# A change to a kernel

A Trainium2 kernel in raw Bass. Each change is traced through the code before it is run; then its result is given, and at the end why.

## The inputs

From the reference program:

~~~python
D_MODEL = 1024
BATCH = 1
SEQ = 256
DEPTH = 2
N_MIXERS = 2
MLA_HEADS = 8
MLA_Q_RANK = 384
MLA_KV_RANK = 256
MLA_NOPE_DIM = 128
MLA_ROPE_DIM = 64
MLA_V_DIM = 128
ROPE_THETA = 10000.0
MOBA_HEADS = 8
MOBA_HEAD_DIM = D_MODEL // MOBA_HEADS
MOBA_BLOCK = 256
MOBA_TOP_K = 3
REL_BUCKETS = 32
REL_MAX_DISTANCE = 1024
D_FF = 4 * D_MODEL
Q_BLOCK = 128
RMS_EPS = 1e-6
N_MLA_LAYERS = (DEPTH + 1) // 2
N_MOBA_LAYERS = DEPTH // 2
DEPTH_2 = 1
GRID_W = 64
CTX_LEN = 256
EPS = 1e-6
NA_HEADS = 8
HEAD_DIM = 64
NA_WIDTH = NA_HEADS * HEAD_DIM
NA_ROWS = 8
NA_COLS = 16
SSD_HEADS = 8
SSD_HEAD_DIM = 64
SSD_WIDTH = SSD_HEADS * SSD_HEAD_DIM
SSD_GROUPS = 2
SSD_STATE = 128
SSD_CONV = 3
SSD_CHUNK = 128
GN = SSD_GROUPS * SSD_STATE
XBC_WIDTH = SSD_WIDTH + 2 * GN
MIX_WIDTH = NA_WIDTH + SSD_WIDTH
IN_WIDTH = 3 * NA_WIDTH + SSD_WIDTH + XBC_WIDTH + 2 * SSD_HEADS
D_FF_2 = 2816
FFN_CONV = 3
_drawn_inputs = setup_inputs
def setup_inputs(seed=0):
    out = dict(first_inputs(seed))
    for name, value in second_inputs(seed + 1).items():
        if name != "x":
            out[name + "_2"] = value
    return out
def setup_inputs(seed=0):
    import zlib
    import numpy as np
    out = dict(_drawn_inputs(seed))
    spreads = {}
    factors = {'mla_q_a_norm': 5.154,
     'mla_kv_a_norm': 3.461,
     'mla_q_nope_norm': 5.835,
     'mla_q_rope_norm': 8.0,
     'mla_k_nope_norm': 7.248,
     'mla_k_rope_norm': 8.0,
     'moba_q_norm': 8.0,
     'moba_k_norm': 8.0,
     'ctx_2': 5.284,
     'ada_b_2': 4.563,
     'norm1_w_2': 3.671,
     'rpb_2': 8.0,
     'ssd_conv_b_2': 57.518,
     'a_log_2': 3.469,
     'ssd_d_2': 64.0,
     'ssd_norm_w_2': 5.502,
     'norm2_w_2': 3.37,
     'ffn_conv_b_2': 35.345}
    for name, (base, spread) in spreads.items():
        noise = np.random.default_rng([zlib.crc32(name.encode()), seed]).standard_normal(out[name].shape)
        drawn = base * np.exp(spread * noise) if base else spread * noise
        out[name] = __import__('jax').numpy.asarray(drawn.astype(out[name].dtype))
    for name, factor in factors.items():
        out[name] = (out[name] * factor).astype(out[name].dtype)
    return out
~~~

## The kernel

This version passes the check below. Parts that the changes do not touch are left out, as marked.

~~~python
import math
from contextlib import ExitStack
import numpy as np
import concourse.bass as bass
from concourse import mybir
F32 = mybir.dt.float32
F32R = mybir.dt.float32r
I32 = mybir.dt.int32
ALU = mybir.AluOpType
ACT = mybir.ActivationFunctionType
AX = mybir.AxisListType
P = 128
T = 256
D = 1024
KD = D // P
EPS = 1e-6
H = 8
# ... lines 18 to 20 left out
NA = 512
# ... lines 22 to 30 left out
CONSTS = dict(ident=128, inv_freq=32, upto=256, since=256, after=128, before=128, ones=128, causal=384, grid=128)
# ... lines 32 to 34 left out
    at, out = 0, {}
# ... lines 36 to 45 left out
def alternate(steps):
    seq = [(0, 0), (0, 1), (1, 0)]
    for s in range(1, steps):
        seq += [(0, s + 1)] if s + 1 < steps else []
        seq.append((1, s))
# ... lines 51 to 55 left out
def plan():
    small, at = {}, 0
# ... lines 58 to 62 left out
    for name, n, units, group in GEMMS:
        first_chunk[name], first_unit[name] = chunk, unit
        if name in MLPS:
            for is_down, step in alternate(n // 2):
                if not is_down:
                    released.append(("gemm", unit + step + 1))
                elif step < n // 2 - 1:
                    down += 1
                    released.append(("down", down))
                else:
                    released.append(("small", small[MLPS[name]] + 4))
        else:
            per = units * group // max(n, 1)
            for j in range(n):
                if name == "out" and j:
                    released.append(("down", down + 1) if j == 1 else ("gemm", unit + 2 * (j - 1)))
                    down += j == 1
                elif (j + 1) % group:
                    down += 1
                    released.append(("down", down))
                else:
                    released.append(("gemm", unit + per * (j // group + 1)))
# ... lines 85 to 96 left out
    plan_, at = {}, 0
# ... lines 98 to 103 left out
ADA = ada_schedule(0, 10, 8), ada_schedule(10, 24, 8)
GC, GU, RELEASED, SU = plan()
ROOTS = [(0, 2), (2, 4), (4, 8), (24, 40), (8, 24), (40, 48), (48, 56), (0, 2), (0, 2), (8, 24), (24, 40), (0, 2), (0, 2), (0, 2), (0, 2), (0, 2), (0, 1), (1, 2)]
HI0 = dict(m0=0, h1=4, m1=8, hc=12, hx=16, yT=20, m2=22)
LO = dict(m0=4, h1=24, m1=28, hc=48, hx=52, m2=56)
LO0 = dict(mlp0=4, mlp1=28, glu=56)
HID0 = dict(mlp0=0, mlp1=16, glu=32)
RAW = ("h0", "m0", "h1", "m1")
def causal_order():
    seq = [("S", 0), ("S", 1), ("S", 2)]
    for h in range(H):
        seq.append(("P", h))
        if h + 3 < H:
            seq.append(("S", h + 3))
        seq.append(("O", h))
    seq[-3:-1] = [("P", H - 1), ("O", H - 2)]
    return seq, {x: n for n, x in enumerate(seq)}
DECAY = (1, 2, 4, 5, 7, 8, 10, 11)
SEGMENTS = [("G", 0), ("G", 1), ("K", 1), ("F", 0), ("G", 2), ("G", 3), ("F", 1), ("G", 4), ("G", 5), ("F", 2), ("G", 6),
            ("G", 7), ("F", 3)]
SEGMENT_STEP = {("K", 1): 1, **{("G", h): DECAY[h] - 2 for h in range(1, H)}, **{("F", n): 3 * n + 1 for n in range(4)}}
def grid_order():
    first = [("S", 0), ("S", 1), ("G", 0), ("S", 2)]
    steps = []
    for i in range(2 * H):
        steps.append(("P", i))
        steps.extend(x for x in SEGMENTS if SEGMENT_STEP.get(x) == i)
        if i + 3 < 2 * H:
            steps.append(("S", i + 3))
        if i - 1 in DECAY:
# ... lines 134 to 139 stand in the diff
        if kind in ("S", "P", "T"):
            units[(kind, i)] = n
            n += 1
    return first, steps, units
def spread(ap, at, n):
    dims = [list(x) for x in ap.ap]
    dims.insert(1 + at, [0, n])
    return bass.AP(ap.tensor, ap.offset, dims)
def repeated(ap, at, n):
    return bass.AP(ap.tensor, ap.offset + at, [list(ap.ap[0]), [0, n]])
def program(nc, weights, x_in, ctx_in, cols_in, rows_in, consts_in, pos_col_in, t5_pos_in, t5_cols_in, rpb_in, c_dram,
            final_dram, t5_dram, out):
    with ExitStack() as stack:
        def sbuf(name, shape, dt=F32):
            return stack.enter_context(nc.sbuf_tensor(name, shape, dt))
        def sem(name):
            return stack.enter_context(nc.semaphore(name))
        raw = sbuf("raw", [P, 2, SLOT])
        split = sbuf("split", [P, 2, 2, SLOT], F32R)
        acts = sbuf("acts", [P, 2, 2, 2048], F32R)
        x = sbuf("x", [P, 2, D])
        work = sbuf("work", [P, 6144])
        bias = sbuf("bias", [P, 4096])
        gates = sbuf("gates", [P, 2, D])
        arena = sbuf("arena", [P, 14336])
        cols = sbuf("cols", [P, CA[None]])
        rows = sbuf("rows", [P, RA[None]])
        consts = sbuf("consts", [P, KA[None]])
        stat = sbuf("stat", [P, 384])
        half = sbuf("half", [P, 48])
# ... lines 170 to 193 left out
        att = work[:, 0:4096]
        xn = view(work, 4096, 2, D)
        ada_junk = view(arena, 4096, 2, D)
        c_rows = view(arena, 10240, 2, D)
        ident = const("ident")
        q0 = view(arena, 0, 2, H * 192)
        kv = view(arena, 3072, 2, H * 256)
        qnT = view(arena, 7168, H, T)
        knT = view(arena, 9216, H, T)
        qpT = view(arena, 11264, 4, T)
        kpT = view(arena, 12288, T), view(arena, 12800, T)
        kpe2 = view(arena, 12544, 2, 128)
        proj = view(arena, 7168, 2, 704)
        in_w = view(arena, 8576, KD * 384), view(arena, 8576 + KD * 384, KD * 320)
        uq_w = [view(arena, a, 3 * 512) for a in (3072, 4608, 8576)]
        cT = gates[:, :, :].rearrange("p a b -> p (a b)")[:, 0:1280]
        posb, t5d = bias[:, 3072:3520], bias[:, 3776:3808]
        qkv = view(arena, 0, 2, 3 * D)
        q1T = view(arena, 6144, H, T)
        k1T = view(arena, 8192, H, T)
        relu_t = view(arena, 0, 2, 512)
        square_t = view(arena, 1024, 2, 512)
        ctx = view(work, 0, 2, D)
        nqk = view(arena, 0, 2, 2 * NA)
        nv = view(arena, 2048, 2, NA)
        ncv = view(arena, 3072, 2, NA)
        sz = view(arena, 4096, 2, NA)
        nqT = view(arena, 5120, 4, T), view(arena, 8192, 4, T)
        nkT = view(arena, 6144, 4, 2 * T)
        BT = view(arena, 8192, 2, 2 * T)
        CT = view(arena, 9216, 2, T)
        xsr = view(arena, 9728, 2, NA)
        cxsr = view(arena, 10752, 2, NA)
        Bcr = view(arena, 11776, 2, 2, P)
# ... lines 228 to 233 stand in the diff
        xw = view(work, 2048, 2, 2, NA)
        yrow = view(work, 4096, 2, NA)
        h0T = view(work, 5120, 2, NA)
        gact = view(arena, 1024, 2, T)
        prod_t = view(arena, 2048, 2, T)
        final = arena[:, 8192:8192 + D]
        def raw_down(d):
            at = {KF2 - 2: 6144, KF2 - 1: 7168}.get(d, 4096 + D * (d % 2))
            return arena[:, at:at + D]
        def split_down(d):
            return {KF2 - 2: acts[:, 0, :, 0:1024], KF2 - 1: acts[:, 0, :, 1024:2048]}.get(d, acts[:, 1, :, 1024:2048])
        def t5_ind(b):
            return acts[:, b % 2, :, :].rearrange("p a b -> p (a b)")[:, 0:T5N]
        def t5_unit(b, j):
            return SU["t5" + "abcd"[b]] + j
        t5_rows = bias[:, 0:T5N]
        t5w = [acts[:, 0, 1, 1024 + 224 * k:1024 + 224 * (k + 1)] for k in range(2)]
        def grid_half(which, k):
            return which if k >= 4 else 1 - which
        def grid_pair(which, k, a, n):
            return act_pair(grid_half(which, k), k, a, n)
        def act_pair(which, k, a, n):
            return tuple(acts[:, which, p, k * T + a:k * T + a + n] for p in range(2))
        kpe_zeros = sem("rotary_key_zeros")
        x_in_sb, x0_sq = sem("x_loaded"), sem("x_in_squares")
        ident_in_sb, cols_in_sb = sem("identity_loaded"), sem("cols_loaded")
        front_w = [sem(f"front_weights_loaded{i}") for i in range(8)]
        ctx_in_sb = sem("ctx_loaded")
        params_in, consts_in_sb = sem("params_loaded"), sem("consts_loaded")
        zeros_ready = sem("zero_rows_ready")
        rpb_loaded = sem("rpb_loaded")
        w_loaded = [sem(f"w_loaded{i}") for i in range(2)]
        hi_ready, lo_ready = sem("w_hi_ready"), sem("w_lo_ready")
        gemm_ready, down_used = sem("gemm_ready"), sem("chunk_used")
        out_hi, hidden_hi, glu_taps = sem("head_out_hi_ready"), sem("hidden_hi_ready"), sem("glu_outer_taps")
        down_loaded = [sem(f"glu_down_loaded{i}") for i in range(4)]
        down_gated = sem("glu_down_gated")
        down_hi, down_lo, glu_used = sem("glu_down_hi"), sem("glu_down_lo"), sem("glu_down_used")
        act_hi, act_lo = sem("activation_hi_ready"), sem("activation_lo_ready")
        final_in, c_in = sem("final_loaded"), sem("c_rows_loaded")
        t5_pos_sb, t5_inds = sem("t5_params_loaded"), sem("t5_indicators")
        t5_stored = sem("t5_rows_stored")
        t5_bias_in = sem("t5_bias_loaded")
        gemm_free = [sem(f"gemm_free{i}") for i in range(4)]
        small_ready = sem("small_ready")
        small_free = [sem(f"small_free{i}") for i in range(4)]
        dve_step, pool_step = sem("dve_step"), sem("pool_step")
        normed = sem("rows_normed")
        x_normed = [sem(f"x_normed{t}") for t in range(2)]
        x_added, x_sq = sem("gated_product_added"), sem("x_squares_summed")
        latents_normed, heads_normed = sem("latents_normed"), sem("heads_normed")
        sq_ready, sq_used = sem("squares_ready"), sem("squares_used")
        angles, rotations = sem("angles_ready"), sem("rotations_ready")
        max_ready, exp_done, probs_ready = sem("max_ready"), sem("exp_done"), sem("probs_ready")
        silu_c, squared = sem("silu_c"), sem("relu_squared")
        ada_in = [sem(f"ada_in{i}") for i in range(2)]
        ada_used, mod_ready = sem("ada_used"), sem("modulation_ready")
        means_ready, roots_ready = sem("means_ready"), sem("roots_ready")
        conv_mid, conv_act = sem("conv_centre"), sem("conv_activated")
        sp_abs, sp_exp, sp_u, sp_ln = (sem("softplus_" + n) for n in ("abs", "exp", "one_plus", "ln"))
# ... lines 294 to 299 stand in the diff
        glu_mid, glu_act = sem("glu_centre"), sem("glu_activated")
        out_ready, stored = sem("out_ready"), sem("stored")
        def gbank(u):
            return ps[u % 4]
        def sbank(u):
            return ps[4 + u % 4]
        def gemm_out(eng, u, i=None):
            eng.wait_ge(gemm_ready, u + 1 if i is None else 4 * i + (u + 1))
        def gemm_gone(eng, u):
            eng.wait_ge(gemm_free[u % 4], u // 4 + 1)
        def small_out(eng, u):
            eng.wait_ge(small_ready, u + 1)
        def small_gone(eng, u):
            eng.wait_ge(small_free[u % 4], u // 4 + 1)
        class Steps:
            def __init__(self, eng, semaphore):
                self.eng, self.sem, self.n, self.turn = eng, semaphore, 0, 0
            def step(self, ins):
                ins.then_inc(self.sem, 1)
                self.n += 1
            def settle(self):
                self.eng.wait_ge(self.sem, self.n + self.turn)
            def enter(self, i, per, first=0):
                self.turn, self.per, self.before = per * i - per * first if first else per * i, per, self.n
            def leave(self, turns):
                assert self.n == self.before + self.per
                self.turn, self.n = 0, self.before + self.per * turns
        seq_c, unit_c = causal_order()
        first_w, steps_w, unit_w = grid_order()
        def window_unit(kind, i):
            return SU["na"] + unit_w[(kind, i)]
        seg_bank, y_banks, pair_bank = (gbank(GU["out"]), (gbank(GU["out"] + 1), gbank(GU["out"] + 2)),
                                        gbank(GU["out"] + 3))
        def segment_out(eng, kind, i):
            eng.wait_ge(seg_ready, SEGMENTS.index((kind, i)) + 1)
# ... lines 335 to 344 left out
        def quarters_of(n):
            return att[:, 2048 + 512 * n:2560 + 512 * n].rearrange("p (a b) -> p a b", a=4)
# ... lines 347 to 350 left out
        def value_of(name, n, a=0, m=2):
            at = (0 if name == "hx" else 2048) + 512 * n + T * a
            return att[:, at:at + T * m]
# ... lines 354 to 454 left out
        def _(pool):
# ... lines 456 to 473 left out
            for j in range(2):
                ada_load(j, att)
            roots(7, 8)
            for j in range(2, 10):
                pool.wait_ge(ada_used, j - 1)
                ada_load(j, att)
# ... lines 480 to 497 left out
        def _(pe):
# ... lines 499 to 512 left out
            def flip(u, pieces, large=False):
                (gemm_start if large else small_start)(u)
                for at, src in pieces:
                    k, m = src.shape[0], src.shape[1]
                    ins = pe.transpose((gbank if large else sbank)(u)[0:m, at:at + k], src, ident[0:k, 0:k])
# ... lines 518 to 524 left out
            def flip_x(name, units, n, small=False):
                half, t = n // 2, n % 2
                (small_gone if small else gemm_gone)(pe, units + n)
                flip(SU[name] + n, [(P * f, x[:, t, (4 * half + f) * P:(4 * half + f + 1) * P]) for f in range(4)])
            def rows_units(c, u, kts, width, piece, lhs, group=1, i=None, pitch=0, between=None):
                pieces = range(0, width, piece)
                for g in range(group):
                    weights_in(c + g, i, pitch)
                    w = slot(c + g, kts, width)
                    for m, a in enumerate(pieces):
# ... lines 535 to 548 left out
            def project_and_flip(name, attention, to):
# ... lines 550 to 555 left out
                rows_units(c + 2, u + 2, 4, 512, 512, rows_of(1), 2,
                           between=lambda: [flip_x(to, u, n) for n in range(2)])
                for n in (2, 3):
                    flip_x(to, u, n)
            def rows_of(which, kts=0):
                return [lambda k, t=t: act_pair(which, kts + k, t * P, P) for t in range(2)]
            def cols_unit(c, u, feats, which, i=None, pitch=0, of=act_pair):
                w = slot(c, KD, 256)
                gemm_start(u, i)
                for n, (f, wh) in enumerate(zip(feats, which)):
# ... lines 566 to 579 left out
            def mlp(name, norm, steps, tiles, turns, after=None, then=None):
                c0, u0, d0 = GC[name], GU[name], SU[MLPS[name]]
                seq = alternate(steps)
# ... lines 583 to 588 left out
                def down(n, s, i=None):
# ... lines 590 to 592 left out
                    for half_ in range(2):
                        for t in range(2):
                            for k in range(tiles):
                                kt = (s % 2) * 2 + k
                                ins = product(sbank(d0 + 2 * half_ + t)[:, :], act_pair(1, kt, t * P, P),
                                              tuple(p[:, k, 512 * half_:512 * half_ + 512] for p in w),
                                              i is None and s == 0 and k == 0,
                                              i is None and s == steps - 1 and k == tiles - 1)
                            if i is None and s == steps - 1:
# ... lines 602 to 605 left out
                    if i is not None or s < steps - 1:
# ... lines 607 to 633 left out
            def causal_attention(name, scores, value, count, beside):
                for kind, h in seq_c:
# ... lines 636 to 639 left out
                    elif kind == "P":
                        pe.wait_ge(probs_ready, count + h + 1)
                        pr = att[:, 1024 + 512 * (h % 2):1024 + 512 * (h % 2) + 384]
                        flip(u, [(0, pr[:, 256:384]), (P, pr[:, 0:128]), (2 * P, pr[:, 128:256])])
                    else:
                        small_gone(pe, SU[name] + unit_c[("P", h)])
                        small_start(u)
                        pt = att[:, 2048 + 1024 * (h % 2):2048 + 1024 * (h % 2) + 384]
# ... lines 648 to 667 left out
            def latents_flip(u, fs):
                flip(u, [(T * a + P * t, proj[:, t, f * P:(f + 1) * P]) for a, f in enumerate(fs) for t in range(2)])
# ... lines 670 to 732 left out
            def beside0(kind, h):
                if (kind, h) == ("S", 2):
                    ukv_products(1, 2)
                    for u in range(4, 6):
                        gemm_gone(pe, GU["mla_ukv"] + u)
                if (kind, h) == ("O", 0):
                    ukv_products(1, 3)
                if (kind, h) == ("O", 3):
                    for u in range(6, 8):
                        gemm_gone(pe, GU["mla_ukv"] + u)
# ... lines 743 to 760 left out
            def value_products(c, t):
# ... lines 762 to 772 left out
                elif t:
# ... lines 774 to 786 left out
            def beside1(kind, h):
                if (kind, h) == ("S", 2):
                    value_products(2, 1)
                    for u in range(8, 10):
                        gemm_gone(pe, GU["qkv"] + u)
                if (kind, h) in (("O", 0), ("O", 1)):
                    value_products(3, h)
                if (kind, h) == ("O", 3):
                    for u in range(10, 12):
                        gemm_gone(pe, GU["qkv"] + u)
# ... lines 797 to 806 left out
            def gate_rows(g):
                u = GU["gates"] + g
                gemm_start(u)
                for m in range(4):
                    ins = pe.matmul(gbank(u)[:, P * m:P * m + P], repeated(modr[:, :], 16 + 24 * (g // 2) + 4 * (g % 2) + m, P),
                                    ident, start=True, stop=True)
# ... lines 813 to 859 left out
            for j in range(2):
# ... lines 861 to 863 left out
                if j == 0:
                    gemm_gone(pe, GU["dt"])
                    small_start(SU["dtrow"])
                    for n in range(4):
                        ins = pe.transpose(sbank(SU["dtrow"])[:, 16 * n:16 * n + 16], cum[:, P * n:P * n + P],
                                           ident[0:16, 0:16])
# ... lines 870 to 886 left out
            def cumulative_columns():
# ... lines 888 to 890 left out
                for n in range(4):
                    ins = pe.transpose(sbank(u)[:, 16 * n:16 * n + 16], cum[:, P * n:P * n + P], ident[0:16, 0:16])
# ... lines 893 to 896 left out
                for n, (parts) in enumerate((
                        [("after", 0), ("ones", 1)], [("before", 0)], [("after", 1)], [("before", 1), ("ones", 0)])):
                    for m, (tri, t) in enumerate(parts):
                        ins = pe.matmul(b[:, 16 * n:16 * n + 16], const(tri), dA(2 + t), start=m == 0,
                                        stop=m == len(parts) - 1)
# ... lines 902 to 933 left out
            kc, ku = GC["k"], GU["k"]
            rows_units(kc, ku, KD, 256, 256, both[:2])
            flip(SU["brow"], [(P * (2 * t + g), BT[:, g, T + t * P:T + (t + 1) * P]) for t in range(2) for g in range(2)])
            cols_unit(kc, ku + 2, (0, 1), (1, 1), of=grid_pair)
# ... lines 938 to 945 left out
            rows_units(kc + 1, ku + 3, KD, 256, 256, both[:2])
            def segment_start(kind, i):
                n = SEGMENTS.index((kind, i))
                if n:
                    pe.wait_ge(seg_free, n)
                else:
                    gemm_gone(pe, ku + 2)
            def grid_work(kind, i):
                if kind == "S":
                    u = window_unit(kind, i)
                    h, t = i // 2, i % 2
                    if i == 8:
                        pe.wait_ge(seg_free, SEGMENTS.index(("K", 1)) + 1)
# ... lines 959 to 961 left out
                elif kind == "P":
                    pe.wait_ge(probs_ready, 2 * H + i + 1)
                    pr = att[:, 1024 + 512 * (i % 2):1536 + 512 * (i % 2)]
                    flip(window_unit(kind, i), [(P * k, pr[:, P * k:P * k + P]) for k in range(4)])
                elif kind == "O":
                    a = 64 * (i % 2)
                    for t in range(2):
                        small_gone(pe, window_unit("P", 2 * i + t))
                    if i == 0:
                        gemm_gone(pe, ku + 5)
                    elif i % 2 == 0:
                        pe.wait_ge(pair_free, i // 2)
                    pt = view(att, 2048 + 1024 * (i % 2), 4, T)
                    for k in range(4):
                        val = (nv if k < 2 else ncv)[:, k % 2, i * 64:(i + 1) * 64]
                        ins = pe.matmul(pair_bank[a:a + 64, 0:T], val, pt[:, k, :], start=k == 0, stop=k == 3)
                    if i % 2:
                        ins.then_inc(pair_ready, 1)
                elif kind == "G":
                    segment_start(kind, i)
                    for d in range(2):
                        ins = pe.matmul(seg_bank[:, d * T:(d + 1) * T], repeated(ident, 8 * d + i, P),
                                        cum_rows[:, d * T:(d + 1) * T], start=True, stop=True)
                    ins.then_inc(seg_ready, 1)
                elif kind == "K":
                    segment_start(kind, i)
                    pe.wait_ge(nqk_ready, 3)
                    for at, src_ in key_pieces(i):
                        ins = pe.transpose(seg_bank[:, at:at + P], src_, ident)
                    ins.then_inc(seg_ready, 1)
                elif kind == "F":
                    t, d = i // 2, i % 2
                    segment_start(kind, i)
                    for g in range(2):
# ... lines 996 to 1015 stand in the diff
            for u in range(GU["v"], GU["v"] + 4):
                gemm_gone(pe, u)
            for u in range(2):
                small_gone(pe, SU["xsrow"] + u)
            for d in range(2):
                small_gone(pe, SU["state"] + d)
            pe.wait_ge(zeros_ready, 3)
            for kind, i in first_w:
                grid_work(kind, i)
            cols_unit(kc + 1, ku + 5, (0, 1), (1, 1), of=grid_pair)
            for kind, i in steps_w[:-1]:
                grid_work(kind, i)
            def out_chunk(g, half, ks=range(4)):
                weights_in(GC["out"] + 2 * g + half)
                w = slot(GC["out"] + 2 * g + half, 4, 512)
                for t, lhs in enumerate(rows_of(1, 4 * g)):
                    u = GU["out"] + 2 * half + t
                    if g == 0 and 0 in ks:
                        gemm_start(u)
                    for k in ks:
                        ins = product(gbank(u)[:, :], lhs(k), tuple(p[:, k, :] for p in w), g == 0 and k == 0,
                                      g == 1 and k == 3)
                    if g:
                        ins.then_inc(gemm_ready, 1)
                if g == 0 and 3 in ks:
                    ins.then_inc(down_used, 1)
            pe.wait_ge(pair_free, 3)
            pe.wait_ge(y_free, 1)
            pe.wait_ge(seg_free, len(SEGMENTS))
# ... lines 1045 to 1060 left out
            for half_ in range(2):
                for t in range(2):
# ... lines 1063 to 1065 left out
                    pe.matmul(sbank(u)[:, :], ident, x[:, t, 512 * half_:512 * half_ + 512], start=True, stop=False)
# ... lines 1067 to 1098 left out
        def _(act):
# ... lines 1100 to 1105 left out
            def copy(out_, in_, scale=None):
                if scale is None:
                    return act.activation(out_, in_, ACT.Copy)
                return act.activation(out_, in_, ACT.Copy, scale=scale)
            def split_hi(c, i=None, pitch=0):
# ... lines 1111 to 1113 left out
                copy(split[:, c % 2, 0, 0:n], raw[:, c % 2, 0:n]).then_inc(hi_ready, 1)
# ... lines 1115 to 1119 left out
            def empty(u, dst, n=512, scale=None, a=0):
                gemm_out(act, u)
                src = gbank(u)[:, a:a + n]
                copy(dst, src, scale).then_inc(gemm_free[u % 4], 1)
            def small_empty(u, dst, n=512, scale=None):
                small_out(act, u)
                copy(dst, sbank(u)[:, 0:n], scale).then_inc(small_free[u % 4], 1)
# ... lines 1127 to 1130 left out
            def pair_empty(u, dst, scale=None):
                small_out(act, u)
                copy(dst, halves(u), scale).then_inc(small_free[u % 4], 1)
            def cols_hi(name, which=0, ns=range(4)):
                for n in ns:
                    k, t = place(name, n)
                    if which:
                        gemm_gone(act, GU[name] + n)
                    else:
                        small_gone(act, SU[name] + n)
                    copy(tokens_of(which, 0, k, t), quarters_of(n)).then_inc(act_hi, 1)
            def two_hi(name, n):
                which = grid_half(int(name == "hc"), 2 * n) if name in ("hc", "hx") else 0
                large = name in ("hc", "m2")
                (gemm_gone if large else small_gone)(act, (GU if large else SU)[name] + n)
                copy(two_of(which, 0, n), value_of(name, n)).then_inc(act_hi, 1)
# ... lines 1147 to 1149 left out
            def x_squares(units, ns, small=False, gated=None):
                for n in ns:
                    if gated is None:
                        (small_gone if small else gemm_gone)(act, units + n)
# ... lines 1154 to 1158 left out
            def norm_second_tile(root):
                act.wait_ge(roots_ready, root)
                copy(xn[:, 1, :], x[:, 1, :], stat[:, 1:2]).then_inc(x_normed[1], 1)
# ... lines 1162 to 1167 left out
            def project_and_cols(name, to):
# ... lines 1169 to 1172 left out
                cols_hi(to)
                used(GC[name] + 3)
                x_squares(GU[name], range(2, 4))
            def mlp(name, steps, turns, hidden, beside=None, peel=0):
                c0, seq = GC[name], alternate(steps)
# ... lines 1178 to 1196 left out
            def latents_out(u, first, count):
                small_out(act, u)
                for f in range(count):
                    k = first + f
                    ins = copy(cT[:, k * T:(k + 1) * T], sbank(u)[:, f * T:(f + 1) * T], col("c_norm", k, 1))
                ins.then_inc(small_free[u % 4], 1)
            def in_rows(part_, width):
                for t in range(2):
                    u = GU["mla_in"] + 2 * part_ + t
                    gemm_out(act, u)
                    copy(proj[:, t, QR * part_:QR * part_ + width], gbank(u)[:, 0:width], stat[:, t:t + 1])\
                        .then_inc(gemm_free[u % 4], 1)
            def squared_rows(n, u, dst):
# ... lines 1210 to 1212 left out
                act.activation(att[:, 512 * (n % 2):512 * (n % 2) + 512], gbank(u)[:, :], ACT.Square).then_inc(sq_ready, 1)
                copy(dst, gbank(u)[:, :]).then_inc(gemm_free[u % 4], 1)
# ... lines 1215 to 1238 left out
            copy(kpT[0][0:64], sbank(SU["kpe"])[0:64, 0:T])
            copy(kpT[1][64:128], sbank(SU["kpe"])[64:128, 0:T]).then_inc(small_free[SU["kpe"] % 4], 1)
# ... lines 1241 to 1250 left out
            def causal_attention(name, count, beside):
                def probabilities(h):
                    b = h % 2
                    act.wait_ge(max_ready, count + h + 1)
                    for tile, a, n in ((1, 0, 256), (0, 256, 128)):
                        ins = act.activation(att[:, 1024 + 512 * b + a:1024 + 512 * b + a + n],
                                             att[:, 512 * b + a:512 * b + a + n], ACT.Exp,
# ... lines 1258 to 1260 left out
                def transposed(h):
                    u = SU[name] + unit_c[("P", h)]
                    small_empty(u, att[:, 2048 + 1024 * (h % 2):2048 + 1024 * (h % 2) + 384], 384)
                def head_out(h):
                    u = SU[name] + unit_c[("O", h)]
                    small_out(act, u)
                    copy(acts[:, 1, 0, h * T:(h + 1) * T], sbank(u)[:, 0:T]).then_inc(out_hi, 1)
# ... lines 1268 to 1285 left out
            def square_relu(name, beside=None, peel=0):
                def hidden(s, i=None):
# ... lines 1288 to 1293 left out
                    copy(hi, square_t[:, s % 2, :]).then_inc(hidden_hi, 1)
# ... lines 1295 to 1308 left out
            with act.Fori(0, 2) as i:
                for j in range(4):
                    used(c0 + j, i, 4)
                    for m in range(j - 1, j + 1) if j % 2 else ():
# ... lines 1313 to 1315 left out
                        act.activation(att[:, 512 * (m % 2):512 * (m % 2) + 512], gbank(u)[:, :], ACT.Square,
                                       scale=stat[:, m % 2:m % 2 + 1]).then_inc(sq_ready, 1)
                        copy(qkv[:, m % 2, bass.ds(i * 1024 + 512 * (m // 2), 512)], gbank(u)[:, :],
# ... lines 1319 to 1369 left out
            for j in range(4):
# ... lines 1371 to 1378 left out
                for n in (2 * j, 2 * j + 1):
                    u, y, m = conv_units[n]
                    gemm_gone(act, u)
# ... lines 1382 to 1389 left out
            for n, dst in enumerate((xsr[:, 0], xsr[:, 1], cxsr[:, 0], cxsr[:, 1])):
                small_empty(SU["xsrow"] + n, dst)
            used(GC["z"])
            used(GC["z"] + 1)
            for t in range(2):
                u = GU["z"] + t
                gemm_out(act, u)
                act.activation(sz[:, t, :], gbank(u)[:, :], ACT.Silu).then_inc(gemm_free[u % 4], 1)
            small_empty(SU["brow"], Bcr[:, :, :, :].rearrange("p a b c -> p (a b c)"))
            def context_keys(j):
                u = GU["k"] + 3 * j + 2
                gemm_out(act, u)
                copy(nkT[:, 2 * j:2 * j + 2, T:2 * T], gbank(u)[:, :].rearrange("p (a b) -> p a b", a=2))\
                    .then_inc(gemm_free[u % 4], 1)
            context_keys(0)
            used(GC["k"])
            for d in range(2):
                small_empty(SU["state"] + d, h0T[:, d, :])
            for n in range(2):
                u = SU["nq"] + n
                small_out(act, u)
                copy(pair(nqT[0], n)[0:64], halves(u)[0:64], 0.125)
                copy(pair(nqT[1], n)[64:128], halves(u)[64:128], 0.125).then_inc(small_free[u % 4], 1)
            pair_empty(SU["nk"], pair(nkT, 0))
            def pair_out(p):
                act.wait_ge(pair_ready, p + 1)
                copy(acts[:, 1, 0, p * T:(p + 1) * T], pair_bank[:, 0:T]).then_inc(out_hi, 1)
            for i in range(2 * H + 1):
                if i < 2 * H:
                    u = window_unit("S", i)
                    act.wait_ge(max_ready, 2 * H + i + 1)
# ... lines 1421 to 1426 stand in the diff
                    act.activation(E[h % 2], E[h % 2], ACT.Exp).then_inc(seg_exp, 1)
                if i == 1:
                    context_keys(1)
                if i == 14:
                    pair_out(2)
                if i:
                    h, t = (i - 1) // 2, (i - 1) % 2
                    u = window_unit("P", i - 1)
                    small_out(act, u)
                    copy(view(att, 2048 + 1024 * (h % 2), 4, T)[:, :, t * P:(t + 1) * P], halves(u, 4, P))\
                        .then_inc(small_free[u % 4], 1)
                if i == 2:
                    segment_out(act, "K", 1)
                    copy(pair(nkT, 1), seg_bank[:, :].rearrange("p (a b) -> p a b", a=2)).then_inc(seg_free, 1)
                if i in (6, 10):
                    pair_out(i // 4 - 1)
                if i == 12:
                    used(GC["k"] + 1)
            pair_out(3)
            used(GC["out"])
            for n in range(2):
                u = window_unit("T", n)
                small_out(act, u)
                for a in range(2):
                    k = 4 + 2 * n + a
                    ins = copy(acts[:, 1, 0, k * T:(k + 1) * T], sbank(u)[:, T * a:T * (a + 1)],
                               col("ssd_norm", 2 * n + a, 1))
                ins.then_inc(act_hi, 1)
            used(GC["out"] + 1)
            used(GC["out"] + 2)
# ... lines 1457 to 1461 left out
            def down_weights(d, i=None):
# ... lines 1463 to 1466 left out
                copy(split_down(d if i is None else 0)[:, 0, :], raw_down(d if i is None else d % 2)).then_inc(down_hi, 1)
            down_weights(0)
            def glu(s, i=None):
# ... lines 1470 to 1483 left out
                copy(acts[:, 1, 0, T * (s % 4):T * (s % 4) + T], prod_t[:, b, :]).then_inc(hidden_hi, 1)
# ... lines 1485 to 1500 left out
        def _(v):
# ... lines 1502 to 1504 left out
            def means_of(at, widths):
# ... lines 1506 to 1512 left out
                roots.append((at, a))
# ... lines 1514 to 1595 left out
            def add_units(units, ns, small=False, gate=None):
                free, bank = (small_free, sbank) if small else (gemm_free, gbank)
                for n in ns:
# ... lines 1599 to 1603 left out
                    else:
                        tm = att[:, 512 * n:512 * (n + 1)]
                        v.tensor_tensor(tm, bank(u)[:, :], gates[:, gate, 512 * half:512 * (half + 1)], ALU.mult)\
                            .then_inc(free[u % 4], 1)
                for n in ns:
                    (small_gone if small else gemm_gone)(v, units + n)
                if gate is not None:
                    for n in ns:
                        half, t = n // 2, n % 2
                        dst = x[:, t, 512 * half:512 * (half + 1)]
                        v.tensor_tensor(dst, dst, att[:, 512 * n:512 * (n + 1)], ALU.add).then_inc(x_added, 1)
# ... lines 1615 to 1621 left out
            def project_and_cols(name, to, gain):
# ... lines 1623 to 1626 left out
                for n in range(2):
                    cols_scale(to, n, gain)
                used(c + 2)
                for n in range(2):
                    cols_lo(to, n)
                add_units(u, range(2, 4))
                for n in range(2, 4):
                    cols_scale(to, n, gain)
                for n in range(2, 4):
                    cols_lo(to, n)
                used(c + 3)
            def mlp(name, steps, hidden, beside):
                c0, seq = GC[name], alternate(steps)
# ... lines 1640 to 1709 left out
            for u in range(2):
                gemm_gone(v, GU["mla_in"] + u)
# ... lines 1712 to 1715 left out
            for u in range(2, 4):
                gemm_gone(v, GU["mla_in"] + u)
# ... lines 1718 to 1726 left out
            kt = [view(att, 2048 + 64 * k, 2, 32) for k in range(4)]
            for k, (a, r) in enumerate(((0, 0), (1, 1), (1, 0), (0, 1))):
# ... lines 1729 to 1739 left out
            tm = [view(att, 2048 + 512 * k, 2, 8, 32) for k in range(4)]
            def scale_q_rope():
                v.wait_ge(roots_ready, 4)
                for u in range(2):
                    gemm_gone(v, GU["mla_uq"] + u)
# ... lines 1745 to 1749 left out
            def scale_q_nope(t):
                if t == 0:
                    v.wait_ge(roots_ready, 5)
                    for u in range(2, 6):
                        gemm_gone(v, GU["mla_uq"] + u)
# ... lines 1755 to 1759 left out
            def rotate_q(t):
                settle()
                for k, (a, r) in enumerate(((0, 0), (1, 1), (1, 0), (0, 1))):
# ... lines 1763 to 1771 left out
            def scale_k_nope(c):
                v.wait_ge(roots_ready, 6 + c)
                for u in range(2 * c, 2 * c + 2):
                    gemm_gone(v, GU["mla_ukv"] + u)
# ... lines 1776 to 1778 left out
            def head_squares(n):
# ... lines 1780 to 1782 left out
                sq = att[:, 512 * t:512 * t + 512].rearrange("p (a b) -> p a b", a=heads_)
                v.tensor_reduce(stat[:, at:at + heads_], sq, AX.X, ALU.add).then_inc(sq_used, 1)
# ... lines 1785 to 1811 left out
            def causal_attention(name, scale, bias_of, count, beside=None):
                def logits(h):
# ... lines 1814 to 1816 left out
                    lg = att[:, 512 * b:512 * b + 384]
# ... lines 1818 to 1820 left out
                    step(v.tensor_reduce(stat[:, 57 + 2 * b:58 + 2 * b], lg[:, 0:256], AX.X, ALU.max, negate=True))
                    v.tensor_reduce(stat[:, 56 + 2 * b:57 + 2 * b], lg[:, 256:384], AX.X, ALU.max, negate=True)\
                        .then_inc(max_ready, 1)
                def normalise(h):
# ... lines 1825 to 1828 left out
                    pr = att[:, 1024 + 512 * b:1024 + 512 * b + 384]
# ... lines 1830 to 1861 left out
            def ada_rows(layer, n):
                if n == 5 and layer == 0:
                    v.wait_ge(silu_c, 1)
                for j, t, which in ADA[layer].get(n, ()):
# ... lines 1866 to 1871 left out
                    ins = v.tensor_tensor_reduce(out=ada_junk[:, t, :], accum_out=modr[:, f:f + 1], scale=1.0, scalar=0.0,
                                                 in0=(bias if layer else att)[:, 2048 * (j % 2) + D * t:2048 * (j % 2) + D * (t + 1)],
# ... lines 1874 to 1913 left out
            def heads_scaled(n):
                v.wait_ge(roots_ready, 10 + n)
                for u in range(4 * n, 4 * n + 4):
                    gemm_gone(v, GU["qkv"] + u)
# ... lines 1918 to 1925 left out
            for i in range(2):
                for j in range(4):
                    used(GC["qkv"] + 4 * i + j)
                    for m in range(j - 1, j + 1) if j % 2 else ():
                        v.wait_ge(sq_ready, 4 * i + 11 + m)
                        sq = att[:, 512 * (m % 2):512 * (m % 2) + 512].rearrange("p (a b) -> p a b", a=4)
                        at = 8 + 16 * i + 8 * (m % 2) + 4 * (m // 2)
                        v.tensor_reduce(stat[:, at:at + 4], sq, AX.X, ALU.add).then_inc(sq_used, 1)
# ... lines 1934 to 1981 left out
            for g in range(4):
                gemm_gone(v, GU["gates"] + g)
# ... lines 1984 to 2039 left out
            def rotate(n):
# ... lines 2041 to 2043 left out
                tm = [view(att, 1024 * (n % 2) + 256 * k, heads_, 32) for k in range(4)]
                for k, (a, r) in enumerate(((0, 0), (1, 1), (1, 0), (0, 1))):
# ... lines 2046 to 2052 left out
                gemm_gone(v, u)
# ... lines 2054 to 2089 left out
            for t in range(2):
                small_gone(v, SU["xsrow"] + t)
                step(v.tensor_tensor(heads(yrow[:, t, :]), heads(xsr[:, t, :]), spread(row("ssd_d"), 1, 64), ALU.mult))
# ... lines 2093 to 2108 left out
            def window_logits(i):
# ... lines 2110 to 2114 left out
                v.tensor_reduce(stat[:, 56 + b:57 + b], sbank(u)[:, :], AX.X, ALU.max, negate=True)\
                    .then_inc(max_ready, 1)
            def window_normalise(i):
# ... lines 2118 to 2121 left out
                pr = att[:, 1024 + 512 * b:1536 + 512 * b]
                v.tensor_scalar(pr, pr, stat[:, 64 + b:65 + b], None, ALU.mult).then_inc(probs_ready, 1)
            def pair_lo(p):
                v.wait_ge(out_hi, 2 * H + p + 1)
                v.tensor_tensor(acts[:, 1, 1, p * T:(p + 1) * T], pair_bank[:, 0:T],
                                acts[:, 1, 0, p * T:(p + 1) * T].bitcast(F32), ALU.subtract)\
                    .then_inc(pair_free, 1)
            parts = ((0, 256, 0, 0), (256, 384, 128, 1), (384, 512, 256, 0), (512, 768, 256, 1))
            def decay(h):
# ... lines 2131 to 2137 left out
                for n, (a, e, src, t) in enumerate(parts):
# ... lines 2139 to 2146 left out
            def matrix(h):
                v.wait_ge(seg_exp, h + 1)
                if h >= 2:
                    v.wait_ge(y_used, h - 1)
                for n, (a, e, src, t) in enumerate(parts):
                    c = 96 + 16 * t + h if n < 2 else 96 + 16 * t + 8 + h
                    ins = v.scalar_tensor_tensor(Wm[:, h % 2, a:e], E[h % 2][:, a:e], stat[:, c:c + 1],
# ... lines 2154 to 2158 left out
            def carried_rows(n):
                t, d = n // 2, n % 2
                tm = arena[:, 1024:1536]
# ... lines 2162 to 2166 left out
                v.wait_ge(seg_free, SEGMENTS.index(("F", n)) + 1)
                settle()
                step(v.tensor_tensor(yrow[:, t, :], yrow[:, t, :], tm, ALU.add))
            def gated_rows(t):
                v.wait_ge(y_ready, t + 1)
                settle()
                v.tensor_tensor(yrow[:, t, :], y_banks[t][:, :], yrow[:, t, :], ALU.add).then_inc(y_free, 1)
                v.wait_ge(y_free, t + 1)
                step(v.tensor_tensor(yrow[:, t, :], yrow[:, t, :], sz[:, t, :], ALU.mult))
            def rows_means():
                settle()
                for t in range(2):
                    sum_squares(yrow[:, t, :], att[:, 512 * t:512 * (t + 1)], t)
                settle()
                means_of(0, [(2, NA)])
            def rows_scaled():
                v.wait_ge(roots_ready, len(roots))
                for t in range(2):
                    ins = v.tensor_scalar(yrow[:, t, :], yrow[:, t, :], stat[:, t:t + 1], None, ALU.mult)
                    if t:
                        ins.then_inc(normed, 1)
                    else:
                        step(ins)
            v.wait_ge(rpb_loaded, 16)
            for i in range(2 * H + 1):
                if i < 2 * H:
                    window_logits(i)
                if i:
                    window_normalise(i - 1)
                if i % 3 == 0 and 3 <= i <= 12:
                    carried_rows(i // 3 - 1)
                if i in DECAY:
                    decay(DECAY.index(i))
                if i - 1 in DECAY:
# ... lines 2201 to 2210 stand in the diff
            pair_lo(3)
            rows_scaled()
            used(GC["out"])
            for n in range(2):
                u, at = window_unit("T", n), (4 + 2 * n) * T
                v.wait_ge(act_hi, HI0["yT"] + n + 1)
                for a in range(2):
                    ins = v.scalar_tensor_tensor(acts[:, 1, 1, at + a * T:at + (a + 1) * T], sbank(u)[:, a * T:(a + 1) * T],
                                                 col("ssd_norm", 2 * n + a, 1),
                                                 acts[:, 1, 0, at + a * T:at + (a + 1) * T].bitcast(F32),
                                                 ALU.mult, ALU.subtract)
                    if a == 0:
                        step(ins)
                ins.then_inc(small_free[u % 4], 1)
            used(GC["out"] + 1)
            for n in range(2):
                add_units(GU["out"], (n,), gate=0)
            used(GC["out"] + 2)
            for n in range(2, 4):
                add_units(GU["out"], (n,), gate=0)
            def down_low(d, i=None):
                k, w = 0 if i is None else i, split_down(d if i is None else 0)
                v.wait_ge(down_hi, 4 * k + (d + 1))
                v.tensor_tensor(w[:, 1, :], raw_down(d if i is None else d % 2), w[:, 0, :].bitcast(F32), ALU.subtract)\
                    .then_inc(down_lo, 1)
            def gate_down(s, i=None):
                k, w = 0 if i is None else i, raw_down(s if i is None else s % 2)
                if i is None and s >= KF2 - 2:
                    v.wait_ge(down_loaded[2 + s % 2], 16)
                else:
# ... lines 2241 to 2316 left out
def constants():
# ... lines 2318 to 2324 left out
    put("ident", np.eye(P))
# ... lines 2326 to 2338 left out
def kernel(**inputs):
# ... lines 2340 to 2350 left out
    def mlp(layer):
        parts = (chunks(g["mlp_w_in"][layer], KD, 256), chunks(g["mlp_w_out"][layer], 2, D))
        return np.stack([parts[down][step] for down, step in alternate(FF // 256)])
# ... lines 2354 to 2410 left out
    t5_cols[:, :, 64] = np.append(t5_thresholds()[1:], 1.0)
# ... lines 2412 to 2435 left out
        return nc.dram_tensor(name, a.shape, mybir.dt.from_np(a.dtype), kind="ExternalInput").ap()
# ... lines 2437 to 2446 left out
~~~

## The check

Each version is built for the chip and then run in the instruction-level simulator with its race detector on. The run must end, and the outputs must be finite and agree with the reference within bounds. A version can fail by a data race, a semaphore race, a deadlock, NaN or inf, wrong values, a read of memory that it has not written, or a refusal by the build. The simulator fills memory that was never written with NaN and refuses most reads of bytes that still belong to an earlier tile.

## Change 1, to the kernel above

~~~diff
--- before.py
+++ after.py
@@ -134,6 +134,8 @@
             steps.append(("Y", DECAY.index(i - 1)))
         if i % 2 == 0 and i:
             steps.append(("O", i // 2 - 1))
+        if i in (11, 13):
+            steps.append(("X", i // 13))
     steps.append(("O", H - 1))
     units, n = {}, 0
     for kind, i in first + steps + [("T", 0), ("T", 1)]:
@@ -228,6 +230,7 @@
         cbm = view(arena, 12288, 2, 768)
         cum, cum_rows = arena[0:16, 13824:14336], arena[:, 13824:14336]
         tmp = lambda k: arena[:, 12288 + 64 * k:12352 + 64 * k]
+        yt = lambda p: att[:, 768:1024] if p == 0 else arena[:, (512, 768, 1536, 1792)[p]:(768, 1024, 1792, 2048)[p]]
         E = (work[:, 0:768], arena[:, 0:768])
         Wm = view(arena, 10752, 2, 768)
         xsT = view(work, 4096, 4, 2 * T)
@@ -294,6 +297,7 @@
         a_exp, dA_ready, ecum_ready = sem("a_exp"), sem("dA_ready"), sem("exp_cum")
         xw_ready, seg_exp = sem("xw_ready"), sem("seg_exp")
         seg_ready, seg_free = sem("segment_ready"), sem("segment_free")
+        yt_out = sem("turned_state_pair_copied")
         y_ready, y_free = sem("state_rows_ready"), sem("state_rows_free")
         pair_ready, pair_free = sem("head_pair_ready"), sem("head_pair_free")
         w_mat, y_used, nqk_ready = sem("mask_matrix_ready"), sem("mask_matrix_used"), sem("nqk_rotated")
@@ -996,20 +1000,23 @@
                         ins = pe.matmul(seg_bank[:, g * 256:(g + 1) * 256], CT[:, g, t * P:(t + 1) * P],
                                         h0T[:, d, g * 256:(g + 1) * 256], start=True, stop=True)
                     ins.then_inc(seg_ready, 1)
+                elif kind == "X":
+                    for t, p in [[(0, p) for p in range(3)], [(0, 3)] + [(1, p) for p in range(4)]][i]:
+                        pe.wait_ge(yt_out, max(p + 1, 3 + i))
+                        ins = pe.transpose(y_banks[t][:, p * P:(p + 1) * P], yt(p)[:, t * P:(t + 1) * P], ident)
+                        if p == 3:
+                            ins.then_inc(y_ready, 1)
                 else:
-                    if i == 0:
-                        for u in (ku + 3, ku + 4):
-                            gemm_gone(pe, u)
+                    a, wm, into = 64 * (i % 2), Wm[:, i % 2, :], y_banks[i // 2 % 2]
+                    if i in (0, 2):
+                        gemm_gone(pe, ku + 3 + i // 2)
+                    elif i % 2 == 0:
+                        pe.wait_ge(yt_out, i // 2 - 1)
                     pe.wait_ge(w_mat, i + 1)
-                    wm = Wm[:, i % 2, :]
-                    for t, parts in enumerate(([(0, 0), (384, 0), (512, 1)], [(128, 0), (256, 1), (640, 1)])):
-                        for m, (at, tile) in enumerate(parts):
-                            ins = pe.matmul(y_banks[t][:, i * 64:(i + 1) * 64], wm[:, at:at + P],
-                                            xsr[:, tile, i * 64:(i + 1) * 64], start=m == 0, stop=m == 2)
-                        if i == H - 1:
-                            ins.then_inc(y_ready, 1)
-                    if i < H - 1:
-                        ins.then_inc(y_used, 1)
+                    for m, (tile, at, to, n) in enumerate(((0, 0, 0, T), (0, 384, 0, P), (1, 256, P, P), (1, 512, 0, T))):
+                        ins = pe.matmul(into[a:a + 64, to:to + n], xsr[:, tile, i * 64:(i + 1) * 64],
+                                        wm[:, at:at + n], start=m == 0, stop=m == 3)
+                    ins.then_inc(y_used, 1)
             for u in range(SU["nq"], SU["nq"] + 2):
                 small_gone(pe, u)
             small_gone(pe, SU["nk"])
@@ -1421,6 +1428,10 @@
                     act.activation(att[:, 1024 + 512 * (i % 2):1536 + 512 * (i % 2)], sbank(u)[:, :], ACT.Exp,
                                    bias=stat[:, 56 + i % 2:57 + i % 2], accum_out=stat[:, 60 + i % 2:61 + i % 2])\
                         .then_inc(small_free[u % 4], 1)
+                if i - 3 in DECAY[1::2]:
+                    p = DECAY.index(i - 3) // 2
+                    act.wait_ge(y_used, 2 * p + 2)
+                    copy(yt(p), y_banks[p % 2][:, 0:T]).then_inc(yt_out, 1)
                 if i - 1 in DECAY:
                     h = DECAY.index(i - 1)
                     act.wait_ge(seg_free, SEGMENTS.index(("G", h)) + 1)
@@ -2201,10 +2212,8 @@
                     matrix(DECAY.index(i - 1))
                 if i == 13:
                     used(GC["k"] + 1)
-                if i == 14:
-                    gated_rows(0)
-                if i == 16:
-                    gated_rows(1)
+                if i in (15, 16):
+                    gated_rows(i - 15)
                 if i in (6, 10, 15):
                     pair_lo(i // 4 - 1)
             rows_means()
~~~

### Trace

1. The hunks, in order.
 - `grid_order` appends `("X", 0)` at step 11 and `("X", 1)` at step 13, on PE only.
 - `yt(p)` names four 256-column fp32 places: p=0 is work 768:1024, p=1 arena 768:1024, p=2 arena 1536:1792, p=3 arena 1792:2048.
 - `yt_out` is a new semaphore.
 - PE kind "Y" now computes head i transposed, into rows `a:a+64` of `y_banks[i // 2 % 2]`, columns 0:256. `y_used` is raised for all 8 heads. "X" transposes `yt` back into `y_banks[t]` and raises `y_ready`.
 - ACT copies `y_banks[p % 2]` to `yt(p)` at i = 5, 8, 11, 14.
 - DVE moves `gated_rows(0)` from i=14 to i=15; `gated_rows(1)` stays at 16.

2. Schedule. `DECAY` is (1,2,4,5,7,8,10,11), so Y0..Y7 are at PE steps 2,3,5,6,8,9,11,12. X0 comes at step 11 after Y6, and X1 at step 13 after Y7. The unit count takes only kinds S, P and T, so X shifts no bank number. The last entry is still `("O", H - 1)`, so `steps_w[:-1]` keeps both X entries.

3. Is the product the same? The old code summed, for target tile 0, Wm 0 (source tile 0), 384 (tile 0) and 512 (tile 1); for target tile 1, 128 (tile 0), 256 (tile 1) and 640 (tile 1). The new entries are (0,0,0,T), covering 0 and 128; (0,384,0,P); (1,256,P,P); and (1,512,0,T), covering 512 and 640. All six terms appear once, each at its target columns. With `xsr` stationary the output is feature by token: 64 partitions, 256 columns, contraction over 128 sources. Operands are SBUF fp32, output is PSUM, and 256 columns fit a bank. The shapes agree.

4. Does `start` clear something live? The Trainium skill's PSUM page says the first matmul clears bits over the bank times the quadrants written. An even head writes partitions 0-63 (quadrants 0, 1), an odd head 64-127 (quadrants 2, 3). The first matmul covers all 256 columns, so the narrower m=1 and m=2 add onto set bits. Head 2p is complete data when head 2p+1 starts, and its quadrants are not touched. Closed.

5. Bank takeover. `GU["out"]` names `seg_bank`, which follows `ku + 2`; `pair_bank` follows `ku + 5`; so the y banks follow `ku + 3` and `ku + 4`. Y0 waits for `gemm_gone(pe, ku + 3)` and writes y bank 0; Y2 waits for `ku + 4` and writes bank 1. Does anyone lose the early `ku + 4` wait? K1, at step 1, keeps `pe.wait_ge(nqk_ready, 3)` for its own inputs. Y0 and Y1 never touch bank 1. Closed.

6. Bank reuse. Y4 waits for `yt_out` 1 (pair 0 copied out of bank 0), Y6 for `yt_out` 2 (pair 1 out of bank 1). ACT waits for `y_used` 2p+2 = 2, 4, 6, 8, attached to the last matmul of heads 1, 3, 5, 7; matmuls complete in program order. The ACT read covers 128 partitions by 256 columns, all written by the two heads.
 X0 waits for max(p+1, 3) = 3, so pair 2 has left bank 0; it writes columns 0:384 there. Pair 3 is meanwhile in bank 1. X1 waits for 4, writes bank 0 columns 384:512, then all 512 of bank 1. No two engines share a bank unordered.

7. Transpose content. `yt(p)` holds heads 2p and 2p+1 on partitions, tokens on columns. `[:, t*P:(t+1)*P]` turned gives tokens by 128 features at columns 128p, the old layout `i * 64`. `y_ready` rises at (0,3) and (1,3), exactly 1 then 2. `gated_rows` reads 512 written columns.

8. Do the `yt` places overlap live data? E[0] is work 0:768 and probabilities start at work 1024, so yt(0) sits between. E[1] is arena 0:768 and the carried `tm` is arena 1024:1536, so the other three miss both; `nv` starts at 2048. But `nqk` is arena 0:2048, and its key halves are 512:1024 and 1536:2048, under yt(1), yt(2) and yt(3). The last printed reader is K1, and ACT passes `segment_out(act, "K", 1)` at i=2 before the first such write at i=8. The keys of `SU["nk"]` were turned earlier, before `pair_empty(SU["nk"], ...)`. DVE's rotated writes precede K1 through `nqk_ready`.
 Work 768:1024 was rotation scratch (`att[:, 1024 * (n % 2) + 256 * k]`, k=3), finished by the same chain. Afterwards `rows_means` writes att 512:1024, over yt(0); DVE has passed `y_ready` 2 in `gated_rows(1)`, which follows PE's read of yt(0) in (1,0). Closed.

9. Old counts on `y_used`. `matrix(h)` waits for h-1, at most 6, meaning head h-2 is finished and its Wm slot free. The extra eighth increment only serves ACT's wait for 8. One incrementing engine, in order, and `>=` waits: no ambiguity. `yt_out` is raised by ACT alone, `y_ready` by PE alone.

10. Can the new waits close a cycle? ACT i=5 needs Y1 (step 3). P3 needs DVE i=4 and Exp of ACT i=3; G3 there needs decay(2), DVE i=4; Y1 needs matrix(1), DVE i=3. None needs ACT 5.
 ACT i=8 needs Y3 (step 6): G5 needs decay(4), DVE i=7; S9's bank needs Exp(7), ACT i=7. Earlier than ACT 8.
 ACT i=11 needs Y5 (step 9): P9 and G7 need DVE i=10, S12 needs Exp(10), Y5 needs matrix(5), DVE i=9. ACT i=10's `pair_out(1)` needs O3, step 8. Open road.
 X0 (step 11): P11 before it needs DVE i=12's normalise, itself fed by Exp(11) in ACT i=11; `yt_out` 3 comes in that ACT iteration. DVE i=11's matrix(6) needs the seventh `seg_exp`, issued after that copy, whose needed Y5 is already past.

11. The tail. ACT i=14 needs `y_used` 8, Y7 at step 12: P12 needs DVE i=13, S15 needs Exp(13), O5 needs the P11 copy in ACT i=12, Y7 needs matrix(7), DVE i=12. X1 at step 13 needs `yt_out` 4 from ACT i=14, whose max comes from `window_logits(14)`; S14 was issued at step 11. P13 needs normalise(13) in DVE i=14, which no longer waits for `y_ready`.
 DVE i=15 does `window_logits(15)` and `window_normalise(14)`, then waits for `y_ready` 1 from step 13. Only then comes `pair_lo(2)`, which O6 at step 14 needs through `pair_free` 3; X1 is ahead of O6, so no ring. Had `gated_rows(0)` stayed at i=14, it would still follow normalise(13).

12. After the loop, PE waits for `y_free` 1 before the output product takes y bank 0; DVE i=15 supplies it. The guard for the second y bank is in lines left out, but `y_free` still reaches 2 at DVE i=16 as before. `gated_rows` keeps its settles and step counts, and all `carried_rows` (i = 3, 6, 9, 12) precede i=15.

13. Weighing. Product terms, bank handovers, scratch places and all four ACT waits close on printed lines. The riskiest new access is ACT's write of yt(1), yt(2) and yt(3) over the old key rows, closed by ACT's own `segment_out(act, "K", 1)` at i=2. Next is X0's overwrite of y bank 0, closed by `max(p + 1, 3 + i)`. The small remaining risk is an unseen use of work 768:1024 in omitted lines. The forecast is that this version passes.

Verdict before the run: it passes the check (chance of passing: 88 in 100).

### Result

The version passed the check.

## Why change 1 passed

A near version produced NaN or inf:

~~~text
NonfiniteError: dt.float32@work_set:[[6144, 128], [1, 768]]_acted has 9125 nonfinite elements, 9.282430013020832%
~~~

From that version to this one (the hunks that bear on the fault; 2 others are left out):

~~~diff
--- before.py
+++ after.py
@@ -231,5 +231,5 @@
         cum, cum_rows = arena[0:16, 13824:14336], arena[:, 13824:14336]
         tmp = lambda k: arena[:, 12288 + 64 * k:12352 + 64 * k]
-        yt = lambda p: att[:, T * (p % 2):T * (p % 2) + T]
+        yt = lambda p: att[:, 768:1024] if p == 0 else arena[:, (512, 768, 1536, 1792)[p]:(768, 1024, 1792, 2048)[p]]
         E = (work[:, 0:768], arena[:, 0:768])
         Wm = view(arena, 10752, 2, 768)
@@ -1435,5 +1432,5 @@
                     p = DECAY.index(i - 3) // 2
                     act.wait_ge(y_used, 2 * p + 2)
-                    copy(yt(p), pair_bank[:, T:2 * T]).then_inc(yt_out, 1)
+                    copy(yt(p), y_banks[p % 2][:, 0:T]).then_inc(yt_out, 1)
                 if i - 1 in DECAY:
                     h = DECAY.index(i - 1)
~~~

The easiest place to break is where the turned pair is parked. The near version used `att[:, T * (p % 2):T * (p % 2) + T]`, work 0:256 or 256:512, inside `E = (work[:, 0:768], ...)`. ACT copies pairs at i = 5, 8, 11 and 14. At i = 5, 8 and 11 the next ACT statement is the `ACT.Exp` over `E[h % 2]` for h = 2, 4 and 6, all in `E[0]`. Where DVE's `decay(h)` had already filled it, the copy replaced 256 of its 768 columns with raw head products, and Exp of large ones overflows.

The message names exactly work 0:768 as the activated set. Its 9125 nonfinite elements are 9.28 percent of 98304, fewer than the 32768 one copy replaces. The head is not named; h = 2 is likely.

The new `yt` line puts pair 0 at work 768:1024, between `E[0]` and the probabilities at 1024. The others go to arena 768:1024, 1536:1792 and 1792:2048, beside `E[1]` (0:768) and the carried `tm` (1024:1536). Those places held rotated keys, whose last printed reader K1 ACT has passed at i = 2 through `segment_out(act, "K", 1)`. The deciding rule comes from the code: a scratch place must miss every tensor live between its producer and its consumer.

On a chip. No chip run of this version is shown, and a pass in the simulator leaves that open.

The trace in hindsight. The forecast was right. Step 8 decided it: it set `yt(0)` against `E[0]` and the probabilities, the other three against `E[1]` and `tm`, and then closed the old key rows. The pass settles step 10's and step 11's ordering in the simulator, and step 13's doubt about omitted uses of work 768:1024. Step 12 rested on a left-out guard for the second y bank; the run found no fault there. Step 13 ranked the key rows as riskiest, while the near run shows that the overlap with `E` is the one that actually broke.

To carry over. When a change parks an intermediate in borrowed scratch, compare its columns with every view of that buffer that is live then, including one another engine fills for the very next instruction on the writing engine.
